# A change to a kernel

A Trainium2 kernel in raw Bass. Each change is traced through the code before it is run; then its result is given, and at the end why.

## The inputs

From the reference program:

~~~python
D_MODEL = 1024
BATCH = 1
SEQ = 256
DEPTH = 2
DEC_BATCH = 8
DEC_SEQ = 1
PAST_LEN = 2048
PAGE_SIZE = 128
N_MIXERS = 2
N_RET_LAYERS = (DEPTH + 1) // 2
N_GLA_LAYERS = DEPTH // 2
RET_HEADS = 4
RET_DK = D_MODEL // RET_HEADS
RET_DV = 2 * RET_DK
RET_CHUNK = 64
ROPE_BASE = 10000.0
GLA_HEADS = 4
GLA_DK = D_MODEL // (2 * GLA_HEADS)
GLA_DV = D_MODEL // GLA_HEADS
GLA_RANK = 16
GLA_TAU = 16.0
GLA_CHUNK = 16
N_EXPERTS = 64
TOP_K = 8
N_GROUPS = 8
TOPK_GROUPS = 4
D_EXPERT = D_MODEL // 4
D_SHARED = D_EXPERT
ROUTED_SCALE = 2.5
MOE_BLOCK = 128
EPS = 1e-6
kernel_name = "hybrid_retnet_gla_moe_adaln_step"
_drawn_inputs = setup_inputs
def setup_inputs(seed: int = 0) -> dict:
    key = jax.random.key(seed)
    ks = iter(jax.random.split(key, 40))
    def nrm(shape, scale):
        return jax.random.normal(next(ks), shape, jnp.float32) * scale
    def gain(shape):
        return 1.0 + nrm(shape, 0.02)
    D = D_MODEL
    ret_w = 2 * RET_HEADS * RET_DK + 2 * RET_HEADS * RET_DV
    gla_w = 2 * GLA_HEADS * GLA_DK + 2 * GLA_HEADS * GLA_DV
    return {
        "x_prompt": nrm((BATCH, SEQ, D), 1.0),
        "x_sample": nrm((DEC_BATCH, DEC_SEQ, D), 1.0),
        "state_ret": nrm((N_RET_LAYERS, DEC_BATCH, RET_HEADS, RET_DK, RET_DV), 0.1),
        "state_gla": nrm((N_GLA_LAYERS, DEC_BATCH, GLA_HEADS, GLA_DK, GLA_DV), 0.1),
        "c_prompt": nrm((BATCH, D), 1.0),
        "c_sample": nrm((DEC_BATCH, D), 1.0),
        "ret_w_in": nrm((N_RET_LAYERS, D, ret_w), D ** -0.5),
        "ret_norm_g": gain((N_RET_LAYERS, RET_HEADS * RET_DV)),
        "ret_w_out": nrm((N_RET_LAYERS, RET_HEADS * RET_DV, D), (RET_HEADS * RET_DV) ** -0.5),
        "gla_w_in": nrm((N_GLA_LAYERS, D, gla_w), D ** -0.5),
        "gla_w_a1": nrm((N_GLA_LAYERS, D, GLA_RANK), D ** -0.5),
        "gla_w_a2": nrm((N_GLA_LAYERS, GLA_RANK, GLA_HEADS * GLA_DK), GLA_RANK ** -0.5),
        "gla_b_a": nrm((N_GLA_LAYERS, GLA_HEADS * GLA_DK), 0.1),
        "gla_norm_g": gain((N_GLA_LAYERS, GLA_HEADS * GLA_DV)),
        "gla_w_out": nrm((N_GLA_LAYERS, GLA_HEADS * GLA_DV, D), (GLA_HEADS * GLA_DV) ** -0.5),
        "ada_w": nrm((DEPTH, D, 6 * D), 0.5 * D ** -0.5),
        "ada_b": nrm((DEPTH, 6 * D), 0.02),
        "norm_mix_g": gain((DEPTH, D)),
        "norm_ffn_g": gain((DEPTH, D)),
        "moe_w_router": nrm((DEPTH, D, N_EXPERTS), D ** -0.5),
        "moe_router_bias": nrm((DEPTH, N_EXPERTS), 0.01),
        "moe_w_gate": nrm((DEPTH, N_EXPERTS, D, D_EXPERT), D ** -0.5),
        "moe_w_up": nrm((DEPTH, N_EXPERTS, D, D_EXPERT), D ** -0.5),
        "moe_w_down": nrm((DEPTH, N_EXPERTS, D_EXPERT, D), D_EXPERT ** -0.5),
        "sh_w_gate": nrm((DEPTH, D, D_SHARED), D ** -0.5),
        "sh_w_up": nrm((DEPTH, D, D_SHARED), D ** -0.5),
        "sh_w_down": nrm((DEPTH, D_SHARED, D), D_SHARED ** -0.5),
        "final_norm_g": gain((D,)),
    }
def setup_inputs(seed=0):
    import zlib
    import numpy as np
    out = dict(_drawn_inputs(seed))
    spreads = {}
    factors = {'ret_norm_g': 2.702, 'gla_norm_g': 5.946, 'final_norm_g': 3.088}
    for name, (base, spread) in spreads.items():
        noise = np.random.default_rng([zlib.crc32(name.encode()), seed]).standard_normal(out[name].shape)
        drawn = base * np.exp(spread * noise) if base else spread * noise
        out[name] = __import__('jax').numpy.asarray(drawn.astype(out[name].dtype))
    for name, factor in factors.items():
        out[name] = (out[name] * factor).astype(out[name].dtype)
    return out
~~~

## The kernel

This version passes the check below. Parts that the changes do not touch are left out, as marked.

~~~python
import concourse.bass as bass
import numpy as np
from concourse import mybir
from contextlib import ExitStack
F32 = mybir.dt.float32
BF16 = mybir.dt.bfloat16
I32 = mybir.dt.int32
ALU = mybir.AluOpType
ACT = mybir.ActivationFunctionType
AX = mybir.AxisListType
P = 128
D = 1024
DC = D // P
TP = 256
NS = 8
T = TP + NS
NCOND = 1 + NS
DEPTH = 2
# ... lines 19 to 21 left out
GH, GDK, GDV = 4, 128, 256
RANK = 16
TAU = 16.0
NE, TOPK, NG, TOPG = 64, 8, 8, 4
DE = D // 4
FC = DE // P
# ... lines 28 to 32 left out
TT = 3
# ... lines 34 to 38 left out
ABSENT = 2 * NS + TP
ROUTER = (DC + 1) * NE
RING = 12
SLOT = 2048
EPI = 4
# ... lines 44 to 96 left out
def build(nc, inp, out):
    ctx = ExitStack()
    with ctx:
        k = Core()
        k.nc, k.inp, k.out = nc, inp, out
        def sb(name, cols, dt=F32, parts=P):
            return ctx.enter_context(nc.sbuf_tensor(name, [parts, cols], dt))
        k.persistent = [nc.alloc_semaphore(name=n) for n in
                        [f"ring_full{s}" for s in range(RING)] + [f"ring_free{s}" for s in range(RING)]
# ... lines 106 to 108 left out
        k.gathered = [[nc.alloc_semaphore(name=f"moe{layer}_{n}") for n in ("rows_gathered", "extra_rows_gathered")]
                      for layer in range(DEPTH)]
        k.router = [nc.alloc_semaphore(name=f"moe{layer}_router_loaded") for layer in range(DEPTH)]
        k.mine = []
        k.pending = None
        k.sem = lambda name: k.mine.append(nc.alloc_semaphore(name=name)) or k.mine[-1]
        k.ring = sb("ring", RING * SLOT)
# ... lines 116 to 118 left out
        k.mod = sb("mod", DEPTH * 48 * NCOND)[:, :].rearrange("p (l g c s) -> p l g c s", l=DEPTH, g=6, c=DC)
        k.gain = sb("gain", DEPTH * 2 * DC * NCOND)[:, :].rearrange("p (l n c s) -> p l n c s", l=DEPTH, n=2, c=DC)
        k.vec = sb("vec", 164)
        k.rstd = sb("rstd", RH * T)
        k.size = 19328
        k.scratch = sb("scratch", k.size)
# ... lines 125 to 129 left out
        k.h_rows = [nc.dram_tensor(f"h_rows{layer}", (ABSENT, D), F32, kind="Internal").ap() for layer in range(DEPTH)]
# ... lines 131 to 135 left out
        k.ada_b = k.vec[:, 0:96].rearrange("p (l g c) -> p l g c", l=DEPTH, g=6)
        k.norm_g = k.vec[:, 96:128].rearrange("p (n l c) -> p l n c", n=2, l=DEPTH)
# ... lines 138 to 140 left out
        k.b_a = k.vec[:, 160:164]
        k.ring_full, k.ring_free = k.persistent[0:RING], k.persistent[RING:2 * RING]
        k.plan, k.issued = plan_loads(inp), 0
        k.stage, k.places = {}, {}
# ... lines 145 to 150 stand in the diff
        gla(k, behind)
        behind = experts(k, 1)
        final(k, behind)
def retire_semaphores(k):
# ... lines 155 to 162 left out
def plan_loads(inp):
    plan = []
    def moe(layer):
        what = f"shared{layer}"
        for name in ("sh_w_gate", "sh_w_up", "sh_w_down"):
            w = inp[name][layer]
            plan.append((what, w.rearrange("(k p) n -> p k n", p=P)))
        for r in range(ROUNDS):
            for name, e in ROUND:
                plan.append((f"moe{layer}", inp[name][layer][r * EPI + e].rearrange(ROWS.format("p"), p=P)))
    def condition(g):
        w = inp["ada_w"][g // 6][:, g % 6 * D:(g % 6 + 1) * D].rearrange("(p k) n -> p k n", k=DC)
        for i in range(4):
            plan.append(("ada", w[:, 2 * i:2 * i + 2, :]))
    for g in range(FIRST):
        condition(g)
    for t in range(24):
        col = IN_ORDER[t] if t < 16 else t
        plan.append(("ret_in", inp["ret_w_in"][0][:, col * 256:(col + 1) * 256].rearrange("(k p) n -> p k n", k=DC)))
        if t in CONDITION_AFTER:
            condition(CONDITION_AFTER[t])
        for i in STATES_AT.get(t, []):
            b, pair = divmod(i, 2)
            plan.append(("ret_state", inp["state_ret"][0, b, 2 * pair:2 * pair + 2]
                         .rearrange("h (c p) n -> p (h c) n", p=P)))
    for half in range(2):
        for h in range(RH):
            plan.append(("ret_out", inp["ret_w_out"][0][h * RDV:(h + 1) * RDV, half * 512:(half + 1) * 512]
# ... lines 191 to 193 left out
    moe(0)
    condition(GLA_FIRST)
    for t, col in enumerate(GLA_ORDER):
        plan.append(("gla_in", inp["gla_w_in"][0][:, col * 256:(col + 1) * 256].rearrange("(k p) n -> p k n", k=DC)))
        if t in GLA_STATES_AT:
            i = GLA_STATES_AT[t]
            plan.append(("gla_state", inp["state_gla"][0, 2 * i:2 * i + 2].rearrange("b h p n -> p (b h) n")))
    condition(GLA_MID)
    for half in range(2):
        for j in range(2):
            plan.append(("gla_out", inp["gla_w_out"][0][j * 512:(j + 1) * 512, half * 512:(half + 1) * 512]
                         .rearrange("(k p) n -> p k n", k=4)))
    condition(GLA_LATE)
    condition(FILL[1])
    moe(1)
    plan.append(("final_gain", inp["final_norm_g"].rearrange("(p k n) -> p k n", p=1, k=1).to_broadcast([P, 2, D])))
    return plan
# ... lines 211 to 213 left out
ROUND = [(n, 2 * p + e) for p in range(EPI // 2) for n in ("moe_w_gate", "moe_w_up") for e in range(2)]\
    + [("moe_w_down", e) for e in range(EPI)]
PLACE = {ne: i for i, ne in enumerate(ROUND)}
LIGHT_ROUND = [(n, e) for n in ("moe_w_gate", "moe_w_up", "moe_w_down") for e in range(EPI)]
LIGHT_PLACE = {ne: i for i, ne in enumerate(LIGHT_ROUND)}
ROWS = "(p k) n -> {} k n"
def slot(k, n, inner):
    s = n % RING
    return k.ring[:, s * SLOT:(s + 1) * SLOT].rearrange("p (k n) -> p k n", n=inner)
# ... lines 223 to 233 stand in the diff
    sp.dma_start(bias, k.inp["moe_router_bias"][layer:layer + 1, :].to_broadcast([P, NE]))\
        .then_inc(k.router[layer], 16)
def router_weights(k):
    both = k.scratch[:, k.size - ROUTER:k.size]
    return both[:, 0:DC * NE].rearrange("p (c e) -> p c e", c=DC), both[:, DC * NE:ROUTER]
def wait_slot(k, pe, n):
    pe.wait_ge(k.ring_full[n % RING], 16 * (n // RING + 1))
def wait_used(k, eng, n):
    eng.wait_ge(k.ring_free[n % RING], n // RING + 1)
class Setup:
    def __init__(self, k, sq, tmp, root):
# ... lines 245 to 251 left out
        sc = k.scratch
        self.xn = sc[:, 0:TT * D].rearrange("p (t d) -> p t d", t=TT)
        self.vn = sc[:, 3072:3072 + 2 * P].rearrange("p (t d) -> p t d", t=2)
        self.cn = sc[0:NCOND, 3400:3400 + D]
    def sync(self, sp):
# ... lines 257 to 263 left out
        at = 0
        for name, rows in (("ada_b", 96), ("norm_mix_g", 16), ("norm_ffn_g", 16), ("ret_norm_g", 16),
# ... lines 266 to 269 left out
            sp.dma_start(self.vn[at % P:at % P + rows, at // P, :], src).then_inc(self.s_vec, 16)
            at += rows
# ... lines 272 to 310 left out
    def vector(self, v):
# ... lines 312 to 316 left out
        nc.vector.tensor_copy(k.before16[:, :], k.const("before"))
# ... lines 318 to 328 left out
        nc.vector.tensor_scalar(self.tmp, k.ps[:, 5, 0:T], 1.0 / D, EPS, ALU.mult, ALU.add).then_inc(self.s_ms, 1)
# ... lines 330 to 361 left out
    to = bass.ds(group * 8, 8)
# ... lines 363 to 369 left out
class Norm:
    def __init__(self, k, layer, which, sq, tmp, root, bank, summed=False):
        self.k, self.layer, self.which = k, layer, which
# ... lines 373 to 395 left out
    def vector(self, v):
        k, nc, layer, which = self.k, self.k.nc, self.layer, self.which
# ... lines 398 to 405 left out
        nc.vector.tensor_scalar(self.tmp, self.sums_at, 1.0 / D, EPS, ALU.mult, ALU.add).then_inc(self.s_ms, 1)
# ... lines 407 to 442 left out
def retention(k):
    nc, inp, out = k.nc, k.inp, k.out
    sc = k.scratch
    at = [0]
    def area(cols):
        at[0] += cols
        assert at[0] <= k.size
        return sc[:, at[0] - cols:at[0]]
# ... lines 451 to 460 left out
    on = area(2 * 1024).rearrange("p (b j n) -> p b j n", b=2, j=2)
    at[0] = here
# ... lines 463 to 467 left out
    at[0] = after_q
# ... lines 469 to 479 left out
    groups = [k.places["ada"][4 * g:4 * g + 4] for g in range(DEPTH * 6)]
    first_gate, last_step = 16, 23
    cos, sin = k.const("cos"), k.const("sin")
    first = Setup(k, squares, tmp[:, 0], tmp[:, 1])
# ... lines 484 to 488 left out
    early = [s for s in k.mine if s not in (s_row, s_crt, s_mod)]
    tr, trs, s_at, s_o, s_st, s_ont = (k.sem(f"ret_{n}") for n in (
# ... lines 491 to 505 left out
    def state(u):
        return slot(k, states[u // 2], 512)[:, 2 * (u % 2):2 * (u % 2) + 2, :]
    def units_at(t):
        return range(UNITS_FROM[t], UNITS_FROM[t + 1]) if t in STATES_AT else []
    with nc.Block() as block:
        @block.sync
        def _(sp):
# ... lines 513 to 518 stand in the diff
        def _(pe):
            def products(g):
                if g:
                    pe.wait_ge(s_row, g)
                cond_products(k, pe, k.ps[:, 4], groups[g])
# ... lines 524 to 528 left out
            def project(t, m, bank, chunk_ready=None, chunks=range(DC)):
                w = slot(k, loads[t], 256)
# ... lines 531 to 545 left out
            def spread_value(u):
# ... lines 547 to 550 left out
                nc.tensor.matmul(k.ps[:, 4 + u % 2, :], k.pick16[0:COPIES, b:b + 1].to_broadcast([COPIES, P]),
# ... lines 552 to 562 left out
            first.tensor(pe)
            pe.wait_ge(first.s_cc, 1)
            products(0)
            pe.wait_ge(first.s_vc, 1)
# ... lines 567 to 569 left out
            pe.wait_ge(first.s_samples, 1)
# ... lines 571 to 643 left out
            def heads(h):
# ... lines 645 to 651 left out
                nc.tensor.matmul(k.ps[:, 4, :], att[:, b, 0:P], vn[:, b, 0, :], start=True, stop=True).then_inc(s_o, 1)
                nc.tensor.matmul(k.ps[:, 5, :], att[:, b, P:TP], vn[:, b, 0, :], start=True, stop=False)
                nc.tensor.matmul(k.ps[:, 5, :], att[:, b, TP:TP + P], vn[:, b, 1, :], start=False, stop=True)\
                    .then_inc(s_o, 1)
# ... lines 656 to 738 left out
        def _(v):
# ... lines 740 to 798 left out
            def keys(h):
# ... lines 800 to 807 left out
                if h >= 2:
                    v.wait_ge(s_o, 2 * h - 2)
# ... lines 810 to 826 left out
            def scale_heads(h):
                a = small[:, h % 2]
                v.wait_ge(s_o, 2 * h + 2)
# ... lines 830 to 900 left out
        def _(act):
            def rows_out(g, rows=cond_rows):
                wait_used(k, act, groups[g][-1])
                if g >= 2:
                    act.wait_ge(s_crt, g - 1)
                nc.scalar.copy(rows[:, g % 2], k.ps[:, 4, 0:256]).then_inc(s_row, 1)
# ... lines 907 to 918 left out
            def samples_out(h):
                act.wait_ge(s_v3t, h + 1)
                nc.scalar.copy(vs[0:COPIES, h * RDV:(h + 1) * RDV], k.ps[0:COPIES, 6, :]).then_inc(s_v3c, 1)
# ... lines 922 to 959 left out
            def state_out(h):
                for c, to in enumerate((q_flat, k_flat)):
                    act.wait_ge(s_st, 2 * h + c + 1)
                    nc.scalar.copy(to[:, 2 * h * T:2 * h * T + 512], k.ps[:, 2 + c, :]).then_inc(c_st, 1)
# ... lines 964 to 988 left out
        def _(pool):
# ... lines 990 to 993 left out
            for i in range(len(states)):
# ... lines 995 to 998 left out
                pool.dma_start(out["ret_sample"][0, b, 2 * pair:2 * pair + 2].rearrange("h (c p) n -> p (h c) n", p=P),
                               slot(k, states[i], 512)).then_inc(s_ldb[i % 8], 16)
# ... lines 1001 to 1011 left out
            clear_semaphores(pool, early)
    k.mine[:] = [s for s in k.mine if s not in early]
    release_semaphores(k, early)
GLA_ORDER = [2, 3, 4, 5, 6, 7, 0, 1, 8, 9, 10, 11]
GLA_FIRST, GLA_MID, GLA_LATE = 8, 9, 10
# ... lines 1017 to 1022 left out
def gla(k, behind):
    nc, inp, out = k.nc, k.inp, k.out
    sc = k.scratch
    at = [0]
    def area(cols):
        at[0] += cols
        assert at[0] <= k.size, at[0]
        return sc[:, at[0] - cols:at[0]]
# ... lines 1031 to 1048 left out
    on = on_flat.rearrange("p (b j n) -> p b j n", b=2, j=2)
# ... lines 1050 to 1059 left out
    assert TAB["decay"][1] >= DC * RANK + GH * GDK
# ... lines 1061 to 1071 left out
    groups = {g: k.places["ada"][4 * g:4 * g + 4] for g in (GLA_FIRST, GLA_MID, GLA_LATE)}
    order = list(groups)
# ... lines 1074 to 1082 left out
    tr, s_at, s_st, s_o, s_ont = (k.sem(f"gla_{n}") for n in (
# ... lines 1084 to 1097 left out
    def state(b, h):
        return slot(k, states[b // 2], GDV)[:, GH * (b % 2) + h, :]
    def gate_weights(sp):
        sp.dma_start(a1, inp["gla_w_a1"][0].rearrange("(c p) r -> p c r", p=P)).then_inc(s_w, 16)
        sp.dma_start(a2, inp["gla_w_a2"][0]).then_inc(s_w, 16)
    behind.next_loads = gate_weights
    with nc.Block() as block:
# ... lines 1105 to 1110 stand in the diff
            load_until(k, sp, groups[GLA_LATE][-1] + 1 + RING)
        @block.gpsimd
        def _(pool):
            behind.pool(pool)
            def free(i):
                pool.wait_ge(s_stb[i], RET_SAMPLES_STORED + 16)
                pool.wait_ge(s_q, 2 * i + 2)
# ... lines 1118 to 1123 left out
            def store_samples(i):
                pool.wait_ge(s_new, 2 * GH * (i + 1))
                pool.dma_start(out["gla_sample"][0, 2 * i:2 * i + 2].rearrange("b h p n -> p (b h) n"),
                               slot(k, states[i], GDV)).then_inc(s_stb[i], 16)
# ... lines 1128 to 1142 left out
        def _(pe):
            behind.tensor(pe)
            def project(t, m, bank, chunks=range(DC), first=False):
                w = slot(k, loads[t], 256)
                for c in chunks:
                    if first:
# ... lines 1149 to 1215 left out
            def heads_rest(h):
                pe.wait_ge(c_s1, h + 1)
                nc.tensor.matmul(k.ps[:, 6, GDV:2 * GDV], q0[:, h, :], s1[:, h % 2], start=False, stop=True)\
                    .then_inc(s_o, 1)
# ... lines 1220 to 1343 left out
        def _(v):
# ... lines 1345 to 1376 left out
            def keys(h):
                v.wait_ge(s_at, h + 1)
                if h >= 2:
                    v.wait_ge(s_o, h - 1)
# ... lines 1381 to 1384 left out
            def prompt_states(h):
                v.wait_ge(s_st, h + 1)
                if h >= 2:
                    v.wait_ge(s_o, h - 1)
# ... lines 1389 to 1405 left out
            def square_heads(h):
                v.wait_ge(s_o, h + 1)
# ... lines 1408 to 1526 left out
        def _(act):
# ... lines 1528 to 1547 left out
            def sample_value_out(h):
                act.wait_ge(s_v3t, h + 1)
                nc.scalar.copy(vs[0:COPIES, h * GDV:(h + 1) * GDV], k.ps[0:COPIES, 6, 0:GDV]).then_inc(s_v3c, 1)
            def key_factors(h):
                for j in range(2):
                    cols = slice(j * P, (j + 1) * P)
# ... lines 1554 to 1558 left out
            def query_factors(h):
                act.wait_ge(s_e, h + 1)
                for j in range(2):
                    cols = slice(j * P, (j + 1) * P)
# ... lines 1563 to 1565 left out
            def values_out(h):
                act.wait_ge(tr, h + 1)
                if h >= 2:
                    act.wait_ge(s_o, h - 1)
                nc.scalar.copy(vn[:, h % 2].rearrange("p j n -> p (j n)"), k.ps[:, 4, :]).then_inc(c_v, 1)
# ... lines 1571 to 1582 left out
            def silu(g, m):
# ... lines 1584 to 1590 left out
            nc.scalar.copy(low, k.ps[0:RANK, 5, 0:T]).then_inc(s_lowc, 1)
# ... lines 1592 to 1645 left out
            wait_used(k, act, groups[GLA_MID][-1])
            nc.scalar.copy(cond_rows[:, 1], k.ps[:, GLA_MID_BANK, 0:256]).then_inc(s_row, 1)
            act.wait_ge(s_out, 2 * 2 * NS)
            for c in range(DC):
                act.wait_ge(s_x, c + 1)
                nc.scalar.activation(squares[:, c, :], k.x[:, c, :], ACT.Square).then_inc(s_sq, 1)
                if c == 4:
                    wait_used(k, act, groups[GLA_LATE][-1])
                    nc.scalar.copy(cond_rows[:, 0], k.ps[:, 1, 0:256]).then_inc(s_row, 1)
# ... lines 1655 to 1669 left out
def final(k, behind):
# ... lines 1671 to 1678 left out
    gain = slot(k, n_gain, D)[:, 0, :]
    with nc.Block() as block:
# ... lines 1681 to 1691 left out
        def _(v):
# ... lines 1693 to 1697 left out
            nc.vector.tensor_scalar(meansq[0:NS, 2:3], k.ps[0:NS, 0, 0:1], 1.0 / D, EPS, ALU.mult, ALU.add)\
# ... lines 1699 to 1703 left out
            for t in range(2):
                for half in range(2):
                    cols = slice(half * 512, (half + 1) * 512)
                    nc.vector.scalar_tensor_tensor(y[:, t, cols], k.ps[:, 2 + 2 * t + half, :], rstd[:, t:t + 1],
                                                   gain[:, cols], ALU.mult, ALU.mult).then_inc(s_half, 1)
# ... lines 1709 to 1718 left out
        def _(sp):
            behind.sync(sp)
            for t in range(2):
                for half in range(2):
                    cols = slice(half * 512, (half + 1) * 512)
                    sp.wait_ge(s_half, 2 * t + half + 1)
                    sp.dma_start(out["y_prompt"][0, t * P:(t + 1) * P, cols], y[:, t, cols]).then_inc(s_st, 16)
            sp.wait_ge(s_st, 16 * 5)
# ... lines 1727 to 1737 stand in the diff
    LAST = ROUNDS - 1
    RANKED = NE - EPI
    def tiles(r):
        return {HEAVY: PAIRS + 1, LAST - 1: 1, LAST: 1}.get(r, PAIRS) if isinstance(r, int) else PAIRS
    def light(r):
        return tiles(r) == 1
    def done_tiles(r, late):
        return sum(tiles(q) for q in range(r)) if isinstance(r, int) else PAIRS * r + late
# ... lines 1746 to 1752 stand in the diff
    hot = area(TT * EPI * CAP // 2).bitcast(BF16).rearrange("p (t e s) -> p t e s", t=TT, e=EPI)
    eye_w = area(PAIRS * TT * EW // 2).bitcast(BF16).rearrange("p (b t n) -> p b t n", b=PAIRS, t=TT)
    slot_area = area((PAIRS + 1) * T // 2)
    slot_token = slot_area.bitcast(BF16).rearrange("p (b t) -> p b t", b=PAIRS + 1)
# ... lines 1757 to 1779 stand in the diff
    rows_at, first_rows_at = (area(PAIRS + 1).bitcast(I32) for _ in range(2))
    wr, bias = router_weights(k)
    score_t = area(T)[0:NE, :]
    def grid():
# ... lines 1784 to 1803 left out
    load_key, load_bonus = (area(NE) for _ in range(2))
    heaviest, lightest = area(8), area(8)
    light_key = beats.rearrange("p t g n -> p (t g n)")[:, 0:NE]
    own_key, own_rank = (area(1) for _ in range(2))
    by_rank = compare[0:NE, NE:NE + RANKED // 2].bitcast(BF16)
# ... lines 1809 to 1822 stand in the diff
    ident16 = k.ident16[:, :]
    ident, ones, iota = k.ident, k.ones, k.const("iota")
    slot_number = iota[:, 1:1 + CAP]
    h_rows = k.h_rows[layer]
    s_w = k.router[layer]
    early = len(k.mine)
    s_frow, s_fcrt, s_fmod = (k.sem(f"{tag}_mod_{n}") for n in ("rows_out", "transposed", "out"))
    s_log, s_sig, s_sc, s_rk, s_ch, s_nat, s_natc, s_kept = (k.sem(f"{tag}_{n}") for n in (
# ... lines 1831 to 1835 left out
    pre = Norm(k, layer, 1, acc, rest[:, 0, 0:T], rest[:, 1, 0:T], bank=0, summed=True)
    routed = [sem for sem in k.mine[early:] if sem is not s_eye]
    s_got, x_row = k.gathered[layer]
    (s_hot, s_idx, s_idxc, s_gat, g_even, g_odd, s_ht, s_htc, s_own, s_sil, s_hid, s_hidt, s_hidtc, s_dn,
     s_rhi, s_rest, s_mid, s_part, s_scat, s_add, s_count) = (k.sem(f"{tag}_{n}") for n in (
         "one_hot", "rows_listed", "rows_listed_out", "gathered", "gathered_out_even",
         "gathered_out_odd", "slots_first", "slots_first_out", "slot_weight", "silu", "hidden",
# ... lines 1843 to 1848 left out
    if layer == 0:
        nxt = Norm(k, 1, 0, squares, rest[:, 0, 0:T], rest[:, 1, 0:T], bank=SUM_BANK)
# ... lines 1851 to 1874 left out
    def place(kind, e, of=PLACE):
        return n_moe + of[(kind, e)]
# ... lines 1877 to 1895 left out
    def place_tokens(v, i):
# ... lines 1897 to 1902 left out
        keys = key.unsqueeze(1).to_broadcast([P, 2, TT, NE])
        bound = lambda a: a.unsqueeze(2).unsqueeze(3).to_broadcast([P, 2, TT, NE])
# ... lines 1905 to 1909 left out
        link(nc.vector.tensor_tensor(found[:, 0:2], found[:, 0:2], low.unsqueeze(2).to_broadcast([P, 2, TT]),
                                     ALU.subtract))
        nc.vector.tensor_tensor(hot[:, :, 0:2, :].rearrange("p t b s -> p b t s"),
                                found[:, 0:2].unsqueeze(3).to_broadcast([P, 2, TT, CAP]),
                                iota[:, 0:CAP].unsqueeze(1).unsqueeze(1).to_broadcast([P, 2, TT, CAP]),
                                ALU.is_equal)
        for j in range(2):
            link(nc.vector.tensor_tensor(w_picked, w_parts,
                                         some[:, j].unsqueeze(3).to_broadcast([P, TT, NE, 3]), ALU.mult))
# ... lines 1919 to 1921 left out
        assert steps[0] == XSTEPS
        v.sem_inc(x_hot, 1)
    def expert_weight(name, e):
        w = inp[name][layer].rearrange("e " + ROWS.format("e p"), p=P)
        return w[bass.ds(e, 1)].rearrange("o p k n -> (o p) k n")
    def load_extra(sp, loads, experts_):
        for kind, j in loads:
            src = expert_weight(("moe_w_gate", "moe_w_up", "moe_w_down")[kind], experts_[j])
            sp.dma_start(slot(k, x_slots[kind, j], src.shape[2]), src)\
                .then_inc(x_dn_load if kind == 2 else x_gu_load, 16)
    def block_expert(sp, at):
        return sp.value_load(extra[0:1, at:at + 1] if isinstance(at, int) else extra[0:1, bass.ds(at, 1)],
# ... lines 1934 to 1936 left out
    def expert_at(eng, i):
        return eng.value_load(order[0:1, bass.ds(i, 1)], min_val=0, max_val=NE - 1)
    DOWN_BANK = (2, 3, 6, 7)
    THIRD_BANK = 7
# ... lines 1941 to 1946 stand in the diff
            .then_inc(k.ring_full[place(*AHEAD) % RING], 16)
        load_until(k, sp, n_sh + 3 + RING)
        def load_round(r, loads, of):
            expert_of = [expert_at(sp, r * EPI + e) for e in range(EPI)]
            for name, e in loads:
                n = place(name, e, of)
# ... lines 1953 to 1959 stand in the diff
        with sp.Fori(HEAVY + 1, LAST - 1) as r:
            load_round(r, ROUND, PLACE)
        announce_branch(sp, "sp")
        load_round(LAST - 1, LIGHT_ROUND, LIGHT_PLACE)
        read_pairs(sp, "sp")
        load_round(LAST, LIGHT_ROUND[:2 * EPI], LIGHT_PLACE)
        expert_of = [expert_at(sp, LAST * EPI + e) for e in range(EPI)]
        for half in range(2):
            cols = slice(half * 512, (half + 1) * 512)
            for e in range(EPI):
                n = place("moe_w_down", e, LIGHT_PLACE)
                if half == 0:
                    sp.wait_ge(k.ring_free[n % RING], LAST + n // RING)
                sp.dma_start(slot(k, n, D)[:, :, cols], expert_weight("moe_w_down", expert_of[e])[:, :, cols])\
                    .then_inc(s_first_half if half == 0 else k.ring_full[n % RING], 16)
    def rounds_pool(pool):
# ... lines 1976 to 1985 left out
        pool.wait_ge(s_kept, 16 * TT)
# ... lines 1987 to 2057 left out
    def wait_light(pe, r, name):
        for e in range(EPI):
            n = place(name, e, LIGHT_PLACE)
            pe.wait_ge(k.ring_full[n % RING], 16 * (r + n // RING + 1))
# ... lines 2062 to 2100 left out
    def hidden_first(pe, p, bank, d, at=0):
        pe.wait_ge(s_hid, d + p + 1)
        for m in range(FC):
            mm = nc.tensor.transpose(k.ps[:, bank, at + m * P:at + (m + 1) * P], hidden_chunk(p, m), ident)
        mm.then_inc(s_hidt, 1)
    def pe_round(pe, r, late=0):
        first, last = isinstance(r, int) and r == 0, isinstance(r, int) and r == LAST
# ... lines 2108 to 2114 left out
        for p in range(0 if light(r) or heavy else PAIRS):
            for j, name in enumerate(("moe_w_gate", "moe_w_up")):
                for e in (2 * p, 2 * p + 1):
                    n = place(name, e)
                    pe.wait_ge(k.ring_full[n % RING], 16 * (r + n // RING + 1))
# ... lines 2120 to 2126 stand in the diff
                        if c == DC - 1:
                            mm.then_inc(k.ring_free[n % RING], 1)
        for j, name in enumerate(("moe_w_gate", "moe_w_up") if heavy else ()):
            for p in range(PAIRS):
                for e in (2 * p, 2 * p + 1):
                    n = place(name, e, LIGHT_PLACE)
                    pe.wait_ge(k.ring_full[n % RING], 16 * (r + n // RING + 1))
                for c in range(DC):
                    for e in (2 * p, 2 * p + 1):
                        n, lo = place(name, e, LIGHT_PLACE), CAP * (e % 2)
                        mm = nc.tensor.matmul(k.ps[lo:lo + CAP, 2 + p, j * DE:(j + 1) * DE],
                                              xg[:, p, c, lo:lo + CAP], slot(k, n, DE)[:, c, :],
# ... lines 2139 to 2141 left out
                        elif c == DC - 1 and j == 1 and e == 1:
# ... lines 2143 to 2145 left out
        if not first:
# ... lines 2147 to 2151 left out
        for p in range(min(tiles(r), PAIRS)):
            if heavy:
                hidden_first(pe, p, 6, d, at=p * DE)
            else:
                hidden_first(pe, p, 6 + p, d)
        if not last:
            if not first:
# ... lines 2159 to 2163 left out
            elif isinstance(r, int) and light(r + 1):
# ... lines 2165 to 2167 left out
        if light(r):
            pe.wait_ge(s_hidtc, d + 1)
            if last:
                pe.wait_ge(s_first_half, 16 * EPI)
# ... lines 2172 to 2175 left out
        for p in range(0 if light(r) else PAIRS):
            pe.wait_ge(s_hidtc, d + 2)
            for e in (2 * p, 2 * p + 1):
                n = place("moe_w_down", e)
                pe.wait_ge(k.ring_full[n % RING], 16 * (r + n // RING + 1))
# ... lines 2181 to 2209 left out
    def rounds_tensor(pe):
# ... lines 2211 to 2233 left out
        cond_transpose(k, k.ps[:, 2], fill_rows).then_inc(s_fcrt, 1)
# ... lines 2235 to 2258 left out
        pe.wait_ge(s_shh, FC)
# ... lines 2260 to 2297 left out
    def take(eng, r, b, copy, sem, late=0):
        for p in range(tiles(r)):
            eng.wait_ge(s_gat, 2 * done_tiles(r, late) + 2 * p + b + 1)
            copy(xg_of(p)[:, 4 * b:4 * b + 4, :].rearrange("p c n -> p (c n)"), k.ps[:, b, :]).then_inc(sem, 1)
# ... lines 2302 to 2314 left out
    def rank_experts(v):
# ... lines 2316 to 2322 left out
        nc.vector.tensor_tensor(by_rank[:, 0:RANKED], iota[0:NE, 0:RANKED],
                                own_rank[0:NE, 0:1].to_broadcast([NE, RANKED]), ALU.is_equal).then_inc(s_ranked, 1)
# ... lines 2325 to 2328 left out
        for to, of, n in ((EPI, n_heavy, h0 - EPI), (h0, 0, n_heavy), (h0 + n_heavy, h0 - EPI + n_heavy, NE - h0 - n_heavy)):
# ... lines 2330 to 2371 left out
    def add_spread(v, r):
        v.wait_ge(s_add, DC * (r + 1))
        for c in range(DC):
            v.wait_ge(s_scat, DC * r + c + 1)
            nc.vector.tensor_tensor(acc[:, c, :], acc[:, c, :], k.ps[:, c % 2, 0:T], ALU.add).then_inc(s_add, 1)
# ... lines 2377 to 2406 left out
    def vector_round(v, r, late=0, beside=None):
        first, last = isinstance(r, int) and r == 0, isinstance(r, int) and r == LAST
# ... lines 2409 to 2451 left out
        def low_part(q):
            p, half = divmod(q, 2)
            cols = slice(half * 512, (half + 1) * 512)
# ... lines 2455 to 2457 left out
        for q in range(0 if last else 2 * tiles(r)):
            p, half = divmod(q, 2)
            cols = slice(half * 512, (half + 1) * 512)
# ... lines 2461 to 2466 left out
            nc.vector.tensor_copy(parts_of(p)[:, 1, cols], rest[:, half]).then_inc(s_mid, 1)
# ... lines 2468 to 2484 left out
    def scalar_round(act, r, late=0):
        first, last = isinstance(r, int) and r == 0, isinstance(r, int) and r == LAST
        heavy = tiles(r) > PAIRS
        d = done_tiles(r, late)
        for p in range(tiles(r)):
# ... lines 2490 to 2495 left out
            nc.scalar.activation(silu[:, p, :], k.ps[:, bank, 0:DE], ACT.Silu).then_inc(s_sil, 1)
# ... lines 2497 to 2501 left out
        def hidden_out(p, bank, at=0):
# ... lines 2503 to 2515 left out
        for q in range(2 * tiles(r)):
            p, half = divmod(q, 2)
            cols = slice(half * 512, (half + 1) * 512)
            rows_done(act, r, p, half, d)
            if last:
                nc.scalar.copy(last_rows[:, cols], k.ps[:, 6 + half, :]).then_inc(s_part, 1)
                continue
            nc.scalar.copy(parts_of(p)[:, 0, cols], k.ps[:, 6 + half, :]).then_inc(s_rhi, 1)
            if heavy and q == 1:
                hidden_out(PAIRS, 3)
    def rounds_vector(v):
# ... lines 2527 to 2547 left out
        mine = gscore.unsqueeze(3).to_broadcast([P, TT, NG, NG])
        other = gscore.unsqueeze(2).to_broadcast([P, TT, NG, NG])
        nc.vector.tensor_tensor(beats, other, mine, ALU.is_gt)
        link(nc.vector.tensor_tensor(ties, other, mine, ALU.is_equal))
        tri = k.const("gtri").rearrange("p (g n) -> p g n", g=NG).unsqueeze(1).to_broadcast([P, TT, NG, NG])
# ... lines 2553 to 2556 left out
        open_ = gmask.unsqueeze(3).to_broadcast([P, TT, NG, 8])
# ... lines 2558 to 2582 left out
        row_numbers(PAIRS, bank=6, to=first_rows_at).then_inc(s_idxc, 1)
# ... lines 2584 to 2586 left out
        link(nc.vector.tensor_tensor(weight, weight, total.unsqueeze(2).to_broadcast([P, TT, NE]), ALU.mult))
        link(nc.vector.tensor_scalar(weight, weight, SCALE, None, ALU.mult))
        link(nc.vector.tensor_copy(w_parts[:, :, :, 0], weight))
        link(nc.vector.tensor_tensor(w_rest, weight, w_parts[:, :, :, 0], ALU.subtract))
        link(nc.vector.tensor_copy(w_parts[:, :, :, 1], w_rest))
        link(nc.vector.tensor_tensor(w_parts[:, :, :, 2], w_rest, w_parts[:, :, :, 1], ALU.subtract))
        nc.vector.tensor_copy(eye_w[:, :, :, P:EW], w_parts[:, :, 0:EPI, :].rearrange(
            "p t (b e) s -> p b t (e s)", b=PAIRS)).then_inc(s_w0, 1)
# ... lines 2595 to 2600 stand in the diff
        list_order(v)
        next_slots(v, 1, [expert_at(v, EPI + e) for e in range(EPI)])
        take(v, 0, 0, nc.vector.tensor_copy, g_even)
        v.wait_ge(s_idx, 2)
        row_numbers(PAIRS, bank=6).then_inc(s_idxc, 1)
        vector_round(v, 0)
        vector_round(v, 1, beside=count_blocks)
        vector_round(v, 2, beside=find_experts)
# ... lines 2609 to 2611 left out
            if r == LAST - 1:
                announce_branch(v, "v")
            vector_round(v, r)
        read_pairs(v, "v")
# ... lines 2616 to 2630 stand in the diff
        act.wait_ge(s_log, 1)
        nc.scalar.activation(score_t, k.ps[0:NE, 1, 0:T], ACT.Sigmoid).then_inc(s_sig, 1)
        token_rows_out(0, P)
        token_rows_out(1, P)
        for m in range(FC):
# ... lines 2636 to 2639 left out
            nc.scalar.activation(sh_silu[:, m], k.ps[:, 2 + m, 0:T], ACT.Silu).then_inc(s_shs, 1)
            if m == 0:
                token_rows_out(2, NS)
        for c in range(DC):
# ... lines 2644 to 2647 left out
            nc.scalar.copy(acc[:, c, :], k.ps[:, DOWN_BANK[c % 4], 0:T]).then_inc(s_shx, 1)
        take(act, 0, 1, nc.scalar.copy, g_odd)
# ... lines 2650 to 2659 left out
    (x_hot, x_idx, x_idxc, x_gat, x_ht, x_got, x_tok, x_gu, x_sil, x_hid, x_hidt, x_hidtc, x_dn, x_hi,
     x_rest, x_part, x_scat, x_add, x_step, x_own, x_go, x_keep) = (k.sem(f"{tag}_extra_{n}") for n in (
         "one_hot", "rows_listed", "rows_listed_out", "gathered", "slots_first", "gathered_out",
         "slots_first_out", "gate_up", "silu", "hidden", "hidden_transposed", "hidden_transposed_out", "down",
# ... lines 2664 to 2670 left out
    def tail_sync(sp):
# ... lines 2672 to 2675 left out
        k.issued = n_end
        load_until(k, sp, n_end + KEPT)
# ... lines 2678 to 2788 left out
    def tail_vector(v):
# ... lines 2790 to 2799 left out
        with nc.body(more, valid_engines=here):
# ... lines 2801 to 2804 left out
            with v.Fori(0, pairs) as i:
# ... lines 2806 to 2812 left out
                nc.vector.scalar_tensor_tensor(hid[:, 0, :], silu[:, 0, :], slot_weight[:, 0:1],
                                               k.ps[:, 2, DE:2 * DE], ALU.mult, ALU.mult).then_inc(x_hid, 1)
                for half in range(2):
                    cols = slice(half * 512, (half + 1) * 512)
# ... lines 2817 to 2820 left out
                    nc.vector.tensor_copy(row_parts[:, 0, 1, cols], rest[:, half]).then_inc(x_rest, 1)
# ... lines 2822 to 2844 left out
    def tail_scalar(act):
# ... lines 2846 to 2849 left out
        with nc.body(more, valid_engines=here):
            scalar_round(act, LAST)
            with act.Fori(0, pairs) as i:
# ... lines 2853 to 2863 left out
                nc.scalar.activation(silu[:, 0, :], k.ps[:, 2, 0:DE], ACT.Silu).then_inc(x_sil, 1)
                act.wait_ge(x_hidt, i + 1)
                nc.scalar.copy(hid_t[:, 0].rearrange("p m s -> p (m s)"), k.ps[:, 3, 0:DE]).then_inc(x_hidtc, 1)
# ... lines 2867 to 2884 left out
        if layer == 0:
            nxt.scalar(act)
            wait_used(k, act, next_group[-1])
            nc.scalar.copy(next_rows(k), k.ps[:, 4, 0:256]).then_inc(tail.s_rows, 1)
# ... lines 2889 to 2918 left out
~~~

## The check

Each version is built for the chip and then run in the instruction-level simulator with its race detector on. The run must end, and the outputs must be finite and agree with the reference within bounds. A version can fail by a data race, a semaphore race, a deadlock, NaN or inf, wrong values, a read of memory that it has not written, or a refusal by the build. The simulator fills memory that was never written with NaN and refuses most reads of bytes that still belong to an earlier tile.

## Change 1, to the kernel above

~~~diff
--- before.py
+++ after.py
@@ -145,6 +145,7 @@
         for n, (what, _) in enumerate(k.plan):
             k.stage.setdefault(what, n)
             k.places.setdefault(what, []).append(n)
+        k.early = {k.stage[f"moe{layer}"] + i for layer in range(DEPTH) for i in range(EARLY)}
         k.dve = Chain(k.persistent[2 * RING])
         retention(k)
         behind = experts(k, 0)
@@ -223,11 +224,24 @@
 def load_until(k, sp, last):
     while k.issued < min(last, len(k.plan)):
         n = k.issued
+        k.issued += 1
+        if n in k.early:
+            continue
         src = k.plan[n][1]
         if n >= RING:
             sp.wait_ge(k.ring_free[n % RING], n // RING)
         sp.dma_start(slot(k, n, src.shape[2]), src).then_inc(k.ring_full[n % RING], 16)
-        k.issued += 1
+EARLY = 2
+BESIDE = [14144, 8320]
+BLOCK = (TT * D) + 6 * DE
+def early_slot(k, layer, i):
+    at = BESIDE[layer] + 64 + i * SLOT
+    return k.scratch[:, at:at + SLOT].rearrange("p (k n) -> p k n", n=DE)
+def load_early(k, sp, layer):
+    for i in range(EARLY):
+        n = k.stage[f"moe{layer}"] + i
+        wait_slot(k, sp, n - RING)
+        sp.dma_start(early_slot(k, layer, i), k.plan[n][1]).then_inc(k.ring_full[n % RING], 16)
 def load_router(k, sp, layer):
     wr, bias = router_weights(k)
     sp.dma_start(wr, k.inp["moe_w_router"][layer].rearrange("(c p) e -> p c e", p=P)).then_inc(k.router[layer], 16)
@@ -513,6 +527,7 @@
             first.sync(sp)
             load_until(k, sp, groups[LATE][-1] + 1)
             sp.wait_ge(s_ont, RH)
+            load_early(k, sp, 0)
             load_router(k, sp, 0)
             load_until(k, sp, groups[LATE][-1] + 1 + RING)
         @block.tensor
@@ -1105,6 +1120,9 @@
         @block.sync
         def _(sp):
             behind.sync(sp)
+            load_until(k, sp, groups[GLA_LATE][0])
+            sp.wait_ge(s_o, GH)
+            load_early(k, sp, 1)
             load_until(k, sp, groups[GLA_LATE][-1] + 1)
             sp.wait_ge(s_v3, GH)
             load_router(k, sp, 1)
@@ -1727,11 +1745,14 @@
 def experts(k, layer):
     nc, inp = k.nc, k.inp
     sc = k.scratch
-    at = [0]
-    def area(cols):
-        at[0] += cols
-        assert at[0] <= k.size, at[0]
-        return sc[:, at[0] - cols:at[0]]
+    beside = BESIDE[layer]
+    upto = [beside, k.size - ROUTER, beside + BLOCK]
+    at = [0, beside + BLOCK, beside]
+    def area(cols, part=None):
+        part = int(at[0] + cols > upto[0]) if part is None else part
+        at[part] += cols
+        assert at[part] <= upto[part], (part, at[part])
+        return sc[:, at[part] - cols:at[part]]
     tag = f"moe{layer}"
     old = retire_semaphores(k)
     PAIRS = EPI // 2
@@ -1746,7 +1767,7 @@
     def own_done(r):
         return sum(min(tiles(q), PAIRS) for q in range(r + 1)) if isinstance(r, int) else PAIRS * r + PAIRS
     spare = k.h.rearrange("p c t -> p (c t)")
-    AHEAD = ROUND[0]
+    AHEAD = ROUND[EARLY]
     ahead = spare[:, 0:SLOT].rearrange("p (k n) -> p k n", n=DE)
     xg = area(PAIRS * DC * P).rearrange("p (b c n) -> p b c n", b=PAIRS, c=DC)
     xtok = area(PAIRS * D).rearrange("p (b d) -> p b d", b=PAIRS)
@@ -1757,23 +1778,24 @@
     last_token = slot_area[:, 0:T]
     xg_of = lambda p: xg[:, p] if p < PAIRS else spare[:, 0:D].rearrange("p (c n) -> p c n", c=DC)
     xtok_of = lambda p: xtok[:, p] if p < PAIRS else spare[:, D:2 * D]
-    sh_silu = sc[:, at[0]:at[0] + FC * T].rearrange("p (m t) -> p m t", m=FC)
-    sh_hid = sc[:, at[0] + FC * T:at[0] + 2 * FC * T].rearrange("p (m t) -> p m t", m=FC)
-    silu = area((PAIRS + 1) * DE).rearrange("p (b f) -> p b f", b=PAIRS + 1)
-    hid = area((PAIRS + 1) * DE).rearrange("p (b f) -> p b f", b=PAIRS + 1)
+    sh_hid = xg.rearrange("p b c n -> p (b c n)")[:, 0:FC * T].rearrange("p (m t) -> p m t", m=FC)
+    row_area = area(TT * D, 2)
+    silu = area((PAIRS + 1) * DE, 2).rearrange("p (b f) -> p b f", b=PAIRS + 1)
+    hid = area((PAIRS + 1) * DE, 2).rearrange("p (b f) -> p b f", b=PAIRS + 1)
     hid_t = area((PAIRS + 1) * DE).rearrange("p (b m s) -> p b m s", b=PAIRS + 1, m=FC)
     hot4 = area(TT * P // 2).bitcast(BF16).rearrange("p (t s) -> p t s", t=TT)
     eye_w4 = area(TT * EW4 // 2 + 1).bitcast(BF16)[:, 0:TT * EW4].rearrange("p (t n) -> p t n", t=TT)
     own4 = area(TT * 12).rearrange("p (t n) -> p t n", t=TT)
     third_parts = k.tab[:, 0:3 * D // 2].bitcast(BF16).rearrange("p (s d) -> p s d", s=3)
     assert TAB["decay"][1] >= 3 * D // 2
-    row_area = area(PAIRS * 3 * D // 2)
     row_parts = row_area.bitcast(BF16).rearrange("p (b s d) -> p b s d", b=PAIRS, s=3)
     parts_of = lambda p: row_parts[:, p] if p < PAIRS else third_parts
-    token_rows = row_area.rearrange("p (t d) -> p t d", t=TT)
     last_rows = row_area[:, 0:D]
     rest = area(2 * 512).rearrange("p (b n) -> p b n", b=2)
-    acc = area(DC * T).rearrange("p (c t) -> p c t", c=DC)
+    sh_silu = rest.rearrange("p b n -> p (b n)")[:, 0:FC * T].rearrange("p (m t) -> p m t", m=FC)
+    acc_flat = area(DC * T)
+    acc = acc_flat.rearrange("p (c t) -> p c t", c=DC)
+    token_rows = [xg[:, t].rearrange("p c n -> p (c n)") for t in range(2)] + [acc_flat[:, 0:D]]
     w_parts = area(TT * NE * 3 // 2).bitcast(BF16).rearrange("p (t e s) -> p t e s", t=TT, e=NE)
     own = area(PAIRS * TT * 6).rearrange("p (b t n) -> p b t n", b=PAIRS, t=TT)
     slot_weight = area(PAIRS + 1)
@@ -1809,14 +1831,14 @@
     order = area(NE).bitcast(I32)
     over, left_over = score, biased
     keep_small = area(DC * NS).rearrange("p (c s) -> p c s", c=DC)
-    assert at[0] <= k.size - ROUTER
+    print("AT", at, upto)
     x_gate = k.mod[:, layer, 5]
     squares = acc
     small = acc.rearrange("p c t -> p (c t)")[:, 4 * 512:].rearrange("p (c s) -> p c s", c=DC)
     junk = acc.rearrange("p c t -> p (c t)")[:, 0:4 * 512].rearrange("p (j n) -> p j n", j=4)
     sums = heaviest[:, 0:4]
     next_group = k.places["ada"][4 * GLA_FIRST:4 * GLA_FIRST + 4]
-    fill_rows = hid_t.rearrange("p b m s -> p (b m s)")[:, 256:512]
+    fill_rows = acc_flat[:, D:D + 256]
     fill = k.places["ada"][4 * FILL[layer]:4 * FILL[layer] + 4]
     n_sh, n_moe = k.stage[f"shared{layer}"], k.stage[f"moe{layer}"]
     n_end = n_moe + ROUNDS * RING
@@ -1941,6 +1963,11 @@
     def rounds_sync(sp):
         load_until(k, sp, n_sh + 3 + RING - 1)
         sp.wait_ge(s_count, 1)
+        for name, e in ROUND[0:EARLY]:
+            n = place(name, e)
+            wait_slot(k, sp, n)
+            wait_used(k, sp, n - RING)
+            sp.dma_start(slot(k, n, DE), expert_weight(name, expert_at(sp, EPI + e))).then_inc(k.ring_full[n % RING], 16)
         wait_used(k, sp, n_sh + 1)
         wait_slot(k, sp, place(*AHEAD))
         sp.dma_start(ahead, expert_weight(AHEAD[0], expert_at(sp, EPI + AHEAD[1])))\
@@ -1953,7 +1980,7 @@
                 src = expert_weight(name, expert_of[e])
                 sp.wait_ge(k.ring_free[n % RING], r + n // RING)
                 sp.dma_start(slot(k, n, src.shape[2]), src).then_inc(k.ring_full[n % RING], 16)
-        load_round(1, ROUND[1:], PLACE)
+        load_round(1, ROUND[EARLY + 1:], PLACE)
         with sp.Fori(2, HEAVY) as r:
             load_round(r, ROUND, PLACE)
         load_round(HEAVY, LIGHT_ROUND, LIGHT_PLACE)
@@ -2120,7 +2147,11 @@
                 for c in range(DC):
                     for e in (2 * p, 2 * p + 1):
                         n, lo = place(name, e), CAP * (e % 2)
-                        w = ahead if isinstance(r, int) and r == 1 and (name, e) == AHEAD else slot(k, n, DE)
+                        w = slot(k, n, DE)
+                        if first and (name, e) in ROUND[0:EARLY]:
+                            w = early_slot(k, layer, ROUND.index((name, e)))
+                        elif isinstance(r, int) and r == 1 and (name, e) == AHEAD:
+                            w = ahead
                         mm = nc.tensor.matmul(k.ps[lo:lo + CAP, 2 + p, j * DE:(j + 1) * DE],
                                               xg[:, p, c, lo:lo + CAP], w[:, c, :],
                                               start=(c == 0), stop=(c == DC - 1))
@@ -2595,6 +2626,7 @@
         wait_used(k, v, n_sh + 1)
         for m in range(FC):
             v.wait_ge(s_shs, m + 1)
+            v.wait_ge(s_kept, 16)
             nc.vector.tensor_tensor(sh_hid[:, m], sh_silu[:, m], k.ps[:, 4 + m, 0:T], ALU.mult).then_inc(s_shh, 1)
         v.sem_inc(s_add, DC)
         rank_experts(v)
@@ -2616,15 +2648,15 @@
     def rounds_scalar(act):
         def token_rows_out(t, n):
             act.wait_ge(s_nat, t + 1)
-            nc.scalar.copy(token_rows[0:n, t, :].rearrange("p (k q) -> p k q", k=DC),
+            nc.scalar.copy(token_rows[t][0:n, :].rearrange("p (k q) -> p k q", k=DC),
                            k.ps[0:n, 6:8, :].rearrange("p b (q k) -> p k (b q)", k=DC)).then_inc(s_natc, 1)
             act.wait_ge(s_natc, t + 1)
             if t < 2:
-                act.dma_start(h_rows[2 * NS + t * P:2 * NS + (t + 1) * P, :], token_rows[:, t, :])\
+                act.dma_start(h_rows[2 * NS + t * P:2 * NS + (t + 1) * P, :], token_rows[t])\
                     .then_inc(s_kept, 16)
             else:
                 act.dma_start(h_rows[0:2 * NS, :].rearrange("(s n) d -> s n d", n=2),
-                              token_rows[0:n, t, :].unsqueeze(1).to_broadcast([n, 2, D])).then_inc(s_kept, 16)
+                              token_rows[t][0:n, :].unsqueeze(1).to_broadcast([n, 2, D])).then_inc(s_kept, 16)
         pre.scalar(act, score_t)
         wait_used(k, act, fill[-1])
         nc.scalar.copy(fill_rows, k.ps[:, 4, 0:256]).then_inc(s_frow, 1)
~~~

### Trace

1. Hunks, in order.
 - `k.early` collects the plan indices of the first two loads of `moe0` and `moe1`.
 - `load_until` advances `k.issued` first and skips those indices. `load_early` puts their data in `k.scratch` at `BESIDE[layer] + 64 + i * 2048` and increments `ring_full[n % 12]`.
 - The retention SP stream gets `load_early(k, sp, 0)` after `s_ont >= RH`.
 - The GLA SP stream gets `load_until(groups[GLA_LATE][0])`, a wait `s_o >= GH`, and `load_early(k, sp, 1)`.
 - `experts` allocates from three parts. `row_area`, `silu` and `hid` go to part 2. `sh_hid` and two token rows alias `xg`, `sh_silu` aliases `rest`, and the third token row and `fill_rows` alias `acc`.
 - `AHEAD` becomes `ROUND[2]`. Two round-1 loads are issued earlier, and `load_round(1, ...)` starts at `ROUND[3:]`.
 - PE reads `early_slot` in round 0.
 - VectorE gains `v.wait_ge(s_kept, 16)`.
 - ACT uses the new `token_rows` list.

2. Space. `BLOCK` = 3072 + 1536 = 4608 columns. Layer 0: 14144 + 4608 = 18752, and `k.size - ROUTER` = 19328 - 576 = 18752, so part 1 is empty. The areas moved out of the common sum are `row_area` 2·3·1024/2 = 3072 columns, plus `silu` and `hid` at 768 each, 4608 in all. The old assertion held the total to 18752, so part 0 needs at most 14144 and fits. Layer 1 has 8320 columns in part 0 and 18752 - 12928 = 5824 in part 1, again 14144. Whether the items pack without a gap depends on areas that are left out. The `print` is harmless.

3. Does an early slot get overwritten before PE reads it? Relative to `beside`, slot 0 covers 64..2111 and slot 1 covers 2112..4159. `silu` pair 0 is at 3072, and `hid` pairs 0 and 1 are at 3840 and 4096. All of them hold results that follow the gate products of experts 0 and 1. `ROUND[0:2]` is gate 0 and gate 1, both read in pair 0, before `silu[0]` can have its input. `row_area` is written only after the down products. The token rows, which were in `row_area`, have moved away. No overlap in time is visible in the printed lines.

4. Ring counts for the early indices. Let q = n // 12. The early load brings `ring_full` to 16(q+1), and PE round 0 waits for exactly that. PE's `then_inc(k.ring_free[n % RING], 1)` at the last c brings free to q+1. The SP's early round-1 load waits for `wait_slot(n)` and `wait_used(n - 12)`, so the ring slot's old occupant is gone. Round 1 waits for 16(q+2), and the round-2 load waits for free >= q+2. The counts agree. `AHEAD` = up of expert 0: `ROUND[3:]` leaves it out and its round-1 arrival goes to `ahead`, which PE selects by `(name, e) == AHEAD`.

5. Is `v.wait_ge(s_kept, 16)` sound? ACT runs `token_rows_out(0, P)` and then `token_rows_out(1, P)`. Each issues a DMA with `.then_inc(s_kept, 16)`, and nothing waits between the two DMAs. The Trainium skill, in "DMA: Bandwidth & Descriptors", says a DMA's 16 increments come from engines that finish independently, and that two DMAs in flight on one semaphore can fill each other's count. So 16 may be reached while row 0's store still reads `xg[:, 0]`, and `sh_hid` at `xg` columns 0..527 is then overwritten. The old full wait `pool.wait_ge(s_kept, 16 * TT)` did not have this weakness. This is a real hazard. It depends on completion timing, or on the detector objecting to mixed increments. It occurs in layer 0.

6. The waits inside `load_early(k, sp, 0)`. Each names load n - 12. The preceding `load_until(k, sp, groups[LATE][-1] + 1)` has issued everything through LATE's last. Plan lines 191 to 193 are left out, so the exact distance to `moe0` cannot be formed. The scratch that retention still uses at 14208..18303 is also in left-out lines.

7. The same for layer 1, where the plan is printed. Let L = `groups[GLA_LATE][0]`. `condition(GLA_LATE)` appends 4 entries, L..L+3. `condition(FILL[1])` appends L+4..L+7. `moe(1)` first appends three `shared1` entries, L+8..L+10. `k.stage["moe1"]` is therefore L+11.
 - i = 0: n = L+11, so `wait_slot(k, sp, n - RING)` names L-1.
 - i = 1: n = L+12, so it names L.

8. Which loads has SP issued by then? `load_until(k, sp, groups[GLA_LATE][0])` runs `while k.issued < L`, so its last load is L-1. The i = 0 wait can be met. The i = 1 wait asks for `ring_full[L % 12] >= 16 * (L // 12 + 1)`, the arrival of load L itself. Load L is issued only by `load_until(k, sp, groups[GLA_LATE][-1] + 1)`, which stands after `load_early(k, sp, 1)` on the same SP stream.

9. Could L have been issued earlier, or the count reached otherwise? In the printed lines, `tail_sync` issues up to `n_end + KEPT`. L lies 4 + 12 + 4 + 4 + 4 = 28 entries past `n_end` (GLA_FIRST, 12 inputs, four state pairs, GLA_MID, four outputs). That is more than twice the ring, so a kept prefetch reaching L would overrun the 12 slots. The `KEPT` line itself is left out. The previous occupant L-12 takes the semaphore only to 16(L // 12). By step 4 the rounds and early loads add exactly one arrival per index, so there is no surplus 16. The early load i = 0 goes to (L+11) % 12, another semaphore.

10. Is `groups[GLA_LATE]` really that group? It is `k.places["ada"][40:44]`. The printed order after `moe(0)` is 8, 9, 10, then `FILL[1]`, consistent with eight groups placed earlier. The index names the first load of `condition(GLA_LATE)`.

11. Consequence: SP stops at the i = 1 wait. ACT's `wait_used(k, act, groups[GLA_LATE][-1])` then never passes, because PE cannot get those weights. Everything behind it stops, and no other engine issues ring load L.

12. Weighing. Two faults stand: the shared-count wait on `s_kept` in layer 0, met earlier but dependent on timing or on the detector's strictness, and SP waiting for a load it issues later, which holds on every schedule. The certain one ranks first, so the forecast is a hang in the GLA block, with a semaphore race as the main alternative.

Verdict before the run: it deadlocks (chance of passing: 4 in 100).

### Result

The version failed with a semaphore race.

~~~text
SemaphoreRace: DVE (I-6861) waits for semaphore $212 moe0_rows_stored >= 16, which can be met by Activation (I-9309) (incremented it to 16) and also by Activation (I-9319) (incremented it to 48): on hardware the wait may pass after either.
~~~

## Trying a fix

Step 5 found it: DVE's `v.wait_ge(s_kept, 16)` is the wait on `moe0_rows_stored`, and Activation's third store, reaching 48, can also fill it. Only 16 * TT counts all stores. Steps 7 and 8 hold too: SP must issue load L before waiting for it.

~~~diff
--- before.py
+++ after.py
@@ -1121,5 +1121,5 @@
         def _(sp):
             behind.sync(sp)
-            load_until(k, sp, groups[GLA_LATE][0])
+            load_until(k, sp, groups[GLA_LATE][0] + 1)
             sp.wait_ge(s_o, GH)
             load_early(k, sp, 1)
@@ -2627,5 +2627,5 @@
         for m in range(FC):
             v.wait_ge(s_shs, m + 1)
-            v.wait_ge(s_kept, 16)
+            v.wait_ge(s_kept, 16 * TT)
             nc.vector.tensor_tensor(sh_hid[:, m], sh_silu[:, m], k.ps[:, 4 + m, 0:T], ALU.mult).then_inc(s_shh, 1)
         v.sem_inc(s_add, DC)
~~~

A count of 48 needs all three stores. ACT issues the third after `sh_silu` 0, before it needs any `s_shh`, so no cycle is likely. The wait also puts the third store's read of `acc` before ACT's later copies there. In GLA, load L now precedes the second early wait. The remaining risk is scratch still in use at the early slots, or the new aliases of `acc`, whose other users are partly left out. Chance of passing: 66 in 100.

The patched version passed the check.

The run confirms that the patched version passes; it was not run on a chip. The count of 48 cures the race and keeps the reuse of `xg`. It gives up overlap: the first `sh_hid` product now waits for all three stores. The run ended, so in the simulator the new wait closes no cycle. That ACT's copies into `acc` come after the third store rests in part on left-out lines. The `+ 1` in the GLA block was never tested alone, so the hang is not proven by a run.

## Why change 1 failed

An increment that a wait did not count is safe when ordered after the wait or after the increments that it counted; ACT's later stores are ordered after neither. The Trainium skill, in "DMA: Bandwidth & Descriptors", adds that an HWDGE sequencer posts the share of unused engines at once. The 8-sample store has a slowest dimension of 8, so at least 8 of its 16 can arrive before any data lands. On a chip `sh_hid` could overwrite `xg` under the first store and put wrong rows into `h_rows` (not run). Before the change the token rows lay in `row_area`, apart from `sh_hid`.

The trace in hindsight. Step 5 reached the cause but named only two stores in flight; the third, in the `else` branch, also increments `s_kept`. Its "nothing waits between the two DMAs" is too wide: ACT waits there for `s_nat` and `s_natc`, but for no store. Nor is the hazard confined to layer 0, since `experts(k, 1)` builds the same wait and stores.

Step 12 went wrong. It called this fault "dependent on timing or on the detector's strictness" and put the layer-1 hang first as certain. The detector refuses a wait that either of two unordered increments can meet, whichever comes first in the run. `behind.sync(sp)`, which stands before `load_early(k, sp, 1)` on the SP stream and waits for `s_count`, also places that wait ahead of the layer-1 early loads.

Steps 7 and 8 recount correctly: `n - RING` for i = 1 is L, and `load_until(k, sp, groups[GLA_LATE][0])` stops at L-1. That hang is likely a real second fault, but no run showed it. The patched version issues load L before the wait that names it.

Step 3 left out `silu` pairs 1 and 2, at 3328 and 3584, which also lie in early slot 1.

To carry over. When a change makes a buffer's reuse depend on a semaphore shared by several DMAs in flight, check that the wait asks for the full sum of their increments, or that every increment it does not count is ordered after the wait or after the increments that it counts. If two faults are found, rank first the one whose instructions run first, provided the detector reports it whatever the timing.
